# A change to a kernel

A Trainium2 kernel in raw Bass. Each change is traced through the code before it is run; then its result is given, and at the end why.

## The inputs

From the reference program:

~~~python
D_MODEL = 1024
BATCH = 1
SEQ = 256
DEPTH = 2
DEC_BATCH = 8
DEC_SEQ = 4
PAST_LEN = 2048
PAGE_SIZE = 128
RET_HEADS = 4
RET_DK = 64
RET_DV = 128
ML_HEADS = 4
ML_DH = 128
CONV_W = 4
RW_HEADS = 8
RW_DH = 64
RW_LORA_W = 64
RW_LORA_A = 64
RW_LORA_G = 128
RET_W = RET_HEADS * RET_DV
ML_W = ML_HEADS * ML_DH
RW_W = RW_HEADS * RW_DH
BRANCH_W = RET_W
N_BRANCH = 3
RW_COLS = 3 * RW_W + RW_LORA_W + RW_LORA_A + RW_LORA_G
IN_SPLITS = (RET_HEADS * RET_DK, RET_HEADS * RET_DK, RET_W, RET_W,
             ML_W, ML_W, ML_HEADS, ML_HEADS, ML_W,
             RW_COLS, N_BRANCH * D_MODEL)
RW_SPLITS = (RW_W, RW_W, RW_W, RW_LORA_W, RW_LORA_A, RW_LORA_G)
N_IN = sum(IN_SPLITS)
D_FF = 2816
N_EXPERTS = 8
TOP_K = 2
D_FF_EXPERT = 1408
N_DENSE = (DEPTH + 1) // 2
N_MOE = DEPTH // 2
CHUNK = 128
NORM_EPS = 1e-6
GN_EPS = 1e-5
RW_GN_EPS = 64e-5
ROPE_BASE = 10000.0
RW_DECAY_SCALE = 0.606531
kernel_name = 'hybrid_retention_mlstm_rwkv7_moe_step'
~~~

The reference program's inputs, by name, type and shape:

~~~text
x_prompt: float32 [1, 256, 1024]
x_sample: float32 [8, 4, 1024]
state_ret: float32 [2, 8, 4, 64, 128]
state_mlstm_C: float32 [2, 8, 4, 128, 128]
state_mlstm_n: float32 [2, 8, 4, 128]
state_mlstm_m: float32 [2, 8, 4]
state_mlstm_conv: float32 [2, 8, 3, 512]
state_rwkv: float32 [2, 8, 8, 64, 64]
state_rwkv_shift: float32 [2, 8, 1792]
norm_mix: float32 [2, 1024]
w_in: float32 [2, 1024, 7944]
ret_gn: float32 [2, 512]
ml_conv_w: float32 [2, 4, 512]
ml_conv_b: float32 [2, 512]
ml_wq: float32 [2, 4, 128, 128]
ml_wk: float32 [2, 4, 128, 128]
ml_bi: float32 [2, 4]
ml_bf: float32 [2, 4]
ml_gn: float32 [2, 512]
ml_skip: float32 [2, 512]
rw_mu: float32 [2, 1792]
rw_w0: float32 [2, 512]
rw_w2: float32 [2, 64, 512]
rw_a0: float32 [2, 512]
rw_a2: float32 [2, 64, 512]
rw_g2: float32 [2, 128, 512]
rw_kk: float32 [2, 512]
rw_ka: float32 [2, 512]
rw_rk: float32 [2, 512]
rw_gn_w: float32 [2, 512]
rw_gn_b: float32 [2, 512]
w_branch: float32 [2, 3, 512, 1024]
w_out: float32 [2, 1024, 1024]
norm_ffn: float32 [2, 1024]
ffn_w_gate: float32 [1, 1024, 2816]
ffn_w_up: float32 [1, 1024, 2816]
ffn_w_down: float32 [1, 2816, 1024]
moe_router: float32 [1, 1024, 8]
moe_w_gate: float32 [1, 8, 1024, 1408]
moe_w_up: float32 [1, 8, 1024, 1408]
moe_w_down: float32 [1, 8, 1408, 1024]
final_norm: float32 [1024]
~~~

## The kernel

This version passes the check below. Parts that the changes do not touch are left out, as marked.

~~~python
from contextlib import ExitStack
import concourse.bass as bass
import numpy as np
from concourse import mybir
F32 = mybir.dt.float32
ACT = mybir.ActivationFunctionType
ALU = mybir.AluOpType
AX_X = mybir.AxisListType.X
P = 128
DEPTH = 2
D = 1024
KT = D // P
# ... lines 13 to 51 left out
NJOIN = sum(LEVEL_GROUPS)
# ... lines 53 to 158 left out
def most_extra_passes():
    best = {0: 0}
    for rank, width in enumerate(WIDTHS):
        for spent, passes in list(best.items()):
            for extra, tokens in enumerate(range(width + 1, most_tokens(rank) + 1, LOOPW), 1):
# ... lines 164 to 167 left out
assert all(most_tokens(r) <= w + OVERS * LOOPW for r, w in enumerate(WIDTHS))
# ... lines 169 to 195 left out
    def __init__(self, sem, per_layer=1):
        self.sem, self.per = sem, per_layer
    def __call__(self, layer, k=1):
        return self.sem, layer * self.per + k
class Part:
    def __init__(self, whole, offset):
        self.sem, self.whole, self.offset = whole.sem, whole, offset
    def __call__(self, layer, k=1):
        return self.whole(layer, self.offset + k)
class Turns:
    def __init__(self):
        self.turn, self.used = 0, [0] * RING
    def take(self):
        s = self.turn % RING
        n = self.used[s]
        self.turn, self.used[s] = self.turn + 1, n + 1
        return s, n
    def pass_over(self, n):
        for _ in range(n):
            self.take()
    def last_use(self, s):
        return self.used[s]
    def loop(self, i, turns):
        inner = Turns()
        inner.turn = self.turn
        per = [0] * RING
        for k in range(turns):
            per[(self.turn + k) % RING] += 1
        inner.used = [self.used[s] + i * per[s] for s in range(RING)]
        return inner
    def after(self, passes, turns):
        for k in range(turns):
            self.used[(self.turn + k) % RING] += passes
        self.turn += passes * turns
HALF = T // 2
# ... lines 231 to 238 stand in the diff
FIRST_SLOT = [0 if u % 3 == 0 else 2 * (u % 3) for u in range(ND)]
FIRST_SLOT[-2:] = [2, 0]
ENDED = [0]
for _kind, _ in DENSE:
    ENDED.append(ENDED[-1] + (1 if _kind == "gu" else 2))
def before_in_slots(u):
    return max((v for v in range(u) if FIRST_SLOT[v] == FIRST_SLOT[u]), default=None)
def loads_into(u):
    n = 0
    for v in range(u + 1):
        if FIRST_SLOT[v] == FIRST_SLOT[u]:
            n += 2 if DENSE[v][0] == "down" and DENSE[v][1][0] == 1 else 1
    return n
def dense_loads(n):
    return loads_into(max(v for v in range(ND) if FIRST_SLOT[v] == n // 2 * 2))
def hidden_chunk(i):
    return 2 * i // 8
TOKENS_AT = [0] + [1 + DENSE.index(("gu", _end // 2 - 1)) for _, _end in CHUNKS]
def slab_spent(u, side):
    return STEP_AT[(1, 2) if DENSE[u][0] == "gu" and side == 0 else (1 if DENSE[u][0] == "gu" else side, 4)]
GROUPS = ([("mx", j) for j in range(4)] + [("mif", 0)] + [("mv", j) for j in range(5)] +
          [("rq", j) for j in range(2)] + [("rk", j) for j in range(2)] + [("rv", j) for j in range(5)] +
          [("mo", j) for j in range(4)] + [("rg", j) for j in range(4)] + [("zrw", j) for j in range(ZT)])
NG = len(GROUPS)
# ... lines 263 to 273 left out
assert sum(n for _, n in PLACES) == PRODUCTS * NEARLY_DONE, sum(n for _, n in PLACES)
def units_at(place, product):
    first = 0
# ... lines 277 to 281 left out
def through(kind):
    return 1 + max(n for n, g in enumerate(GROUPS) if g[0] == kind)
# ... lines 284 to 289 left out
NPROJ = sum(not piece_of(*g)[2] for g in GROUPS)
def seq4(ap):
    return ap.rearrange("p (b t) -> p b t", t=ST)
def build(nc, a, o):
    with ExitStack() as ctx:
        def sb(name, shape):
            return ctx.enter_context(nc.sbuf_tensor(name, shape, F32))
        def sig(name, per_layer=1):
            return Signal(ctx.enter_context(nc.semaphore(name)), per_layer)
# ... lines 299 to 301 left out
        ring = sb("ring", [P, RING, SLOT])
# ... lines 303 to 394 left out
        PL = at(25662, NP4, 4 + SB)
# ... lines 396 to 423 left out
        def dense_blocks(u, side):
            if DENSE[u][0] == "gu":
                o = SLOT // 2 * side
                return [dense_slot(u, m)[:, o + 512 * k:o + 512 * k + 512] for m in range(2) for k in range(2)]
            w = P * pairs_of(u)
            return [dense_slot(u, side)[:, w * n:w * n + w] for n in range(4)]
        def pairs_of(u):
            if DENSE[u][0] == "gu":
                return KT // 2
            first, end = CHUNKS[DENSE[u][1][0]]
            return (end - first) // 2
        def weight_sum(u, side, n):
            return WSUM[u % 2][side][:, n - 1, 0:P * pairs_of(u)]
        def part_rows(u, side):
            return PARTS[u % 2][:, 2 * side:2 * side + 2, :]
        def moving(u):
            if DENSE[u][0] == "gu":
                return xn, XT
            c = DENSE[u][1][0]
# ... lines 443 to 470 left out
        assert D + MB // TB * T <= LW["router"]
        pick_two = xn[:, 0:MB // TB, :]
        chosen = y_ret
        pcon = small(NPC)
        lg, top, gt, eq, cum, ex, pos, slot, sel1, sel2 = (small(3, NE) for _ in range(10))
        over = [small(3, NE) for _ in range(OVERS)]
        few, total, own = small(3), small(3), small(3)
        cnt, key, rank, place, width, blocks, upto, before, first, jump = (small(NE) for _ in range(10))
        beats, where = small(NE, NE), small(NE, NE)
        limit, more = small(OVERS, NE), small(OVERS, NE)
        order = small(PLAN_N)
        ended, begun = small(MAXEXTRA, NE), small(MAXEXTRA, NE)
        parts, q = small(4, 3, NE), small(4, 3)
        plan = ctx.enter_context(nc.sbuf_tensor("plan", [1, PLAN_N], mybir.dt.int32))
        def PCON(name, w, rows=P, off=0):
            return pcon[0:rows, PC[name] + off:PC[name] + off + w]
        slot_ld = [sig(f"slot_loaded{s}") for s in range(RING)]
        slot_fr = [sig(f"slab_used{s}") for s in range(RING)]
        ld_head, ld_con, ld_x, ld_lw, ld_hist = sig("ld_head"), sig("ld_con"), sig("ld_x"), sig("ld_lw"), sig("ld_hist")
        ld_c0, ld_n0, ld_ret, ld_rw = sig("ld_c0"), sig("ld_n0"), sig("ld_ret"), sig("ld_rw")
        st_ml, st_small, st_ret, st_rw, st_rws, st_y = (sig("st_ml"), sig("st_small"), sig("st_ret"), sig("st_rw"),
                                                             sig("st_rw_sample"), sig("st_y"))
        dch, ach = sig("vector_chain"), sig("scalar_chain")
        nm_sq, nm_sqv, nm_root, nm_xn = sig("nm_squares_scalar"), sig("nm_squares_vector"), sig("nm_root"), sig("nm_xn", 8)
# ... lines 495 to 502 stand in the diff
        ml_col, ml_colv = sig("ml_col"), sig("ml_colv")
        mqk_p, mqk_e, kdec_ok = sig("mqk_p", 11), sig("mqk_e", 11), sig("kdec_ok")
        ml_bc, ml_wl, ml_ex, ml_pw = sig("ml_bc", 4), sig("ml_wl", 4), sig("ml_ex", 4), sig("ml_pw", 4)
        ml_s = sig("ml_scores", 4)
        ml_nd, ml_ad, ml_h = sig("ml_nd", 4), sig("ml_ad", 4), sig("ml_h", 4)
        ml_cp, ml_cpe, ml_sc, ml_sca = sig("ml_cp"), sig("ml_cpe"), sig("ml_sc", 2), sig("ml_sca", 2)
        ml_zero, ml_samples, ml_sample_v = sig("ml_zero"), sig("ml_samples", 3), sig("ml_samples_vector", 3)
# ... lines 510 to 516 stand in the diff
            return hn_tensor.sem, 2 * q + 1
        def hn_spread(q):
            return hn_tensor.sem, 2 * q + 2
        r_tensor, r_vector, r_scalar = sig("retention_tensor", 12), sig("retention_vector", 8), sig("retention_scalar", 7)
        r_sw, r_kt, r_os, r_ot, r_sp, r_ss = (Part(r_tensor, k) for k in (0, 4, 7, 8, 9, 10))
        r_qr, r_ktd, r_pw = (Part(r_vector, k) for k in (0, 1, 4))
        r_sc, r_o, r_ssa = sig("r_sc", 4), sig("r_o", 4), sig("r_ssa", 2)
        r_oe, r_ose, r_ote, r_spe = (Part(r_scalar, k) for k in (0, 4, 5, 6))
        w_tensor, w_scalar, w_vector = sig("rwkv_tensor", 34), sig("rwkv_scalar", 23), sig("rwkv_vector", 24)
        w_lora, w_ss, w_bo, w_vt, w_g1, w_g2 = (Part(w_tensor, k) for k in (0, 12, 14, 16, 21, 31))
        w_thl, w_lorae, w_ssq, w_boe, w_E, w_vte = (Part(w_scalar, k) for k in (0, 1, 13, 14, 15, 18))
        w_zs, w_sq, w_kr, w_rk, w_kd, w_bd, w_F, w_pre, w_g1e, w_g2e, w_x0, w_km, w_umv = (Part(w_vector, k) for k in
                                                                          (0, 1, 2, 3, 4, 5, 6, 7, 8, 18, 21, 22, 23))
        w_zuv, rw_y, w_ob = sig("w_zero", 4), sig("rw_y"), sig("w_ob", 6)
        w_y, w_ye, w_p, w_pe = sig("w_y", NJOIN), sig("w_ye", NJOIN), sig("w_p", NJOIN), sig("w_pe", NJOIN)
        w_am0, w_am, w_xt = sig("w_first_mask"), sig("w_level_mask", len(LEVELS) - 1), sig("w_transposed", NJOIN)
        def join(m, g):
            return sum(LEVEL_GROUPS[:m]) + g + 1
        w_bt, w_bte = sig("w_bt", 5), sig("w_bte", 5)
        w_r, w_rn, w_u, w_ue, w_s, w_su = (sig("w_r", 5), sig("w_rn", 5), sig("w_u", 5), sig("w_ue", 5),
                                           sig("w_s", 4), sig("w_su", 4))
        w_oe = sig("w_oe", 6)
        w_bk, w_uma = sig("w_decayed_b", 2), sig("w_masked_scalar")
        w_st, w_sta = sig("w_st", 8), sig("w_sta", 8)
# ... lines 541 to 546 stand in the diff
        def part_copied(u, side, n):
            silus = sum(DENSE[v][0] == "gu" for v in range(u + (n == 4 and side == 1)))
            return d_copy.sem, 8 * u + 2 * (n - 1) + side + 1 + silus
# ... lines 550 to 556 stand in the diff
            return d_add.sem, 6 * u + 2 * n + side + 1
        def dense_loaded(u, side):
            return e_ld[FIRST_SLOT[u] + side].sem, 16 * loads_into(u)
        def expert_loads(k):
            return 16 * dense_loads(k) if k < 6 else 0
        def dense_x(k):
            return d_end.sem, ENDED[ND - 2] + k // 2 + 1
        rt_p, rt_v = sig("route_tensor", 4), sig("route_vector", 7)
        rt_part, rt_lg, rt_pos, rt_ct = (Part(rt_p, k) for k in range(4))
        rt_lp, rt_e, rt_sel, plan_ok, rt_q, rt_cr, extra_ok = (Part(rt_v, k) for k in range(7))
        rt_zero = sig("route_zero")
        rt_ex, rt_bc, rt_cha, rt_chd = sig("rt_ex"), sig("rt_bc"), sig("chosen_scalar"), sig("chosen_vector")
        xt_p, xt_a, xt_d = sig("xt_p"), sig("xt_a"), sig("xt_d")
        picked, in_ok, out_ok = sig("pick_chain"), sig("pick_in_ok"), sig("pick_out_ok")
        ga_p, ga_a, ga_d = sig("gather_p"), sig("gather_a"), sig("gather_d")
        e_ld = [sig(f"expert_slab_loaded{s}") for s in range(ETURNS)]
        e_used, e_gate, e_silu, e_hid = sig("expert_slab_used"), sig("expert_gate"), sig("expert_silu"), sig("expert_hidden")
        yg_a, yg_d = sig("yg_a"), sig("yg_d")
        sc_p, sc_e = sig("scatter_p"), sig("scatter_e")
        TOK = ((0, P), (P, P), (TP, TS))
        def vector_squares(n):
            if n == 3:
                return (0, KT - 1)
            return tuple(range(0, KT // 2) if n == 0 else range(KT - 1, KT))
        def square_done(n, k):
            mine = vector_squares(n)
            if k in mine:
                return nm_sqv.sem, sum(len(vector_squares(i)) + 1 for i in range(n)) + mine.index(k) + 1
            others = [i for i in range(KT) if i not in mine]
            return nm_sq.sem, sum(KT - len(vector_squares(i)) for i in range(n)) + others.index(k) + 1
        def rstd_done(n):
            return nm_sqv.sem, sum(len(vector_squares(i)) + 1 for i in range(n + 1))
        def norm_bank(n):
            return 0 if n == 3 else 4
        def sum_bank(n):
            return (3, 0, 3, 5, 4)[n]
        block = ctx.enter_context(nc.Block())
        @block.sync
        def _(sp):
            turns = Turns()
            def load(turns, src, width):
                s, n = turns.take()
                if not isinstance(n, int) or n > 0:
                    sp.wait_ge(slot_fr[s].sem, n)
                sp.dma_start(ring[:, s, 0:width], src).then_inc(slot_ld[s].sem, 16)
            def dense_load(u):
                kind, which = DENSE[u]
# ... lines 604 to 610 stand in the diff
                        sp.wait_ge(slot_fr[s].sem, turns.last_use(s))
                    to = dense_slot(u, side)
                    if kind == "gu":
                        sp.dma_start(to, a["gu"][2 * which + side]).then_inc(e_ld[n].sem, 16)
                        continue
                    (first, end), d = CHUNKS[which[0]], 4 * which[1] + 2 * side
                    to = to[:, 0:2 * P * (end - first)].rearrange("p (d n) -> p d n", d=2)
                    for e in range(2):
                        f0, f1 = max(first, FT * e), min(end, FT * e + FT)
                        if f0 < f1:
                            src = a["down"][KT * e + d:KT * e + d + 2, :, P * (f0 - FT * e):P * (f1 - FT * e)]
                            sp.dma_start(to[:, :, P * (f0 - first):P * (f1 - first)], src.rearrange("d p n -> p d n"))\
                                .then_inc(e_ld[n].sem, 16)
            sp.dma_start(X[:, 0:KT // 2, :], a["x"][:, 0:KT // 2, :]).then_inc(ld_head.sem, 16)
            sp.dma_start(X[:, KT // 2:, :], a["x"][:, KT // 2:, :]).then_inc(ld_x.sem, 16)
            for l in range(DEPTH):
                if l > 0:
                    sp.wait_ge(*x_mix(l - 1, 8))
                    sp.wait_ge(*nm_xn(2 * l - 1, KT))
                for k in range(len(EARLY)):
                    if l > 0 and k < RING:
                        u = max(v for v in range(ND) if FIRST_SLOT[v] == 2 + k // 2 * 2)
                        sp.wait_ge(d_prod.sem, len(STEPS) * u + slab_spent(u, k % 2))
                    load(turns, a["mix"][l, k], SLOT)
                    if k == 1:
                        sp.dma_start(lw[:, :], a["lw"][l]).then_inc(ld_lw.sem, 16)
                    if l == 0 and k == RING - 1:
                        sp.dma_start(gate_bias[:, :], a["bias"]).then_inc(ld_con.sem, 16)
                        sp.dma_start(m0[:, :, :], a["m0"]).then_inc(ld_con.sem, 16)
                        sp.dma_start(con[:, CON_HEAD:], a["con"][:, CON_HEAD:]).then_inc(ld_con.sem, 16)
                rounds = len(UNITS) // 4 - 1
                with sp.Fori(0, rounds) as j:
                    inner = turns.loop(j, 4)
                    for k in range(4):
                        slab = a["mix"][l, bass.ds(j * 4 + (len(EARLY) + k), 1), :, 0:12 * P]
                        load(inner, slab.rearrange("a p n -> p (a n)"), 12 * P)
                turns.after(rounds, 4)
                def first_expert(slabs):
                    for k in slabs:
                        src = a["egu"][k] if k < FT else a["edown"][k - FT, :, 0:D * len(DOWN[k - FT])]
                        sp.dma_start(eslab(k), src).then_inc(e_ld[k].sem, 16)
                sp.wait_ge(*w_sta(l, 8))
                for q in range(2):
                    r = slice(CH * q, CH * q + CH)
                    sp.dma_start(o["rw_s"][l, r, :, :, CH * q:CH * q + CH], S0_rw[r]).then_inc(st_rws.sem, 16)
                if l > 0:
                    sp.wait_ge(*rw_y(l))
                    sp.wait_ge(st_rw.sem, 32 * (l + 1))
                    sp.wait_ge(st_rws.sem, 32 * (l + 1))
                    sp.dma_start(pcon, a["pcon"]).then_inc(ld_con.sem, 16)
# ... lines 661 to 664 left out
                if l == 0:
                    sp.wait_ge(*rw_y(l))
# ... lines 667 to 671 left out
                if l == 0:
                    for u in range(1, ND):
                        dense_load(u)
                    continue
                def expert(p, e):
                    for k in range(ETURNS):
                        sp.wait_ge(e_used.sem, p * ETURNS + (k + 1 - ETURNS))
                        if isinstance(p, int):
                            j = (k - IN_FLIGHT) % ETURNS
                            sp.wait_ge(e_ld[j].sem, p * 16 + (16 if k >= IN_FLIGHT else 0) + expert_loads(j))
# ... lines 682 to 686 left out
                        sp.dma_start(eslab(k)[:, 0:width], src.rearrange("a p n -> p (a n)")).then_inc(e_ld[k].sem, 16)
                for _ in range(RING):
                    s, n = turns.take()
                    sp.wait_ge(slot_fr[s].sem, n)
                    first_expert([s])
                sp.wait_ge(*nm_ms(2 * l + 1))
                first_expert([*range(RING, FREE), ETURNS - 1])
                sp.wait_ge(*plan_ok(0))
                for p in range(1, FIXED):
                    expert(p, sp.value_load(plan[0:1, p:p + 1], min_val=0, max_val=NE - 1))
                sp.wait_ge(*extra_ok(0))
                npass = sp.value_load(plan[0:1, PLAN_N - 1:PLAN_N], min_val=1, max_val=1 + MAXEXTRA)
                with sp.Fori(0, npass) as i:
                    expert(i + FIXED, sp.value_load(plan[0:1, bass.ds(i + FIXED, 1)], min_val=0, max_val=NE - 1))
            for k, n in ((0, 4), (4, 2), (6, 1), (7, 1)):
                sp.wait_ge(*nm_xn(2 * DEPTH, k + n))
                sp.dma_start(o["y"][:, k:k + n, :], xn[:, k:k + n, :]).then_inc(st_y.sem, 16)
            sp.wait_ge(st_y.sem, 64)
        @block.tensor
        def _(pe):
# ... lines 707 to 731 left out
            def groups(l, first, end):
                for n in range(first, end):
# ... lines 734 to 737 left out
                    if kind == "mif":
                        pe.wait_ge(*if_beside(l))
# ... lines 740 to 742 left out
                        last.then_inc(if_part.sem, 1)
# ... lines 744 to 750 left out
                    for k in range(KT):
                        if n == AFTER_IF and k == 4:
                            pe.wait_ge(ld_con.sem, 48)
                            pe.wait_ge(*if_copy(l))
# ... lines 755 to 806 left out
            def mlstm_qk(l):
                pe.wait_ge(*xc_ok(l))
# ... lines 809 to 830 left out
            def sample_scores(l):
                for h in range(NH):
                    for v, src in enumerate((rows[0:NH, 0, TP:T], rows[0:NH, 3, TP:T], arow[0:NH, :], rows[0:NH, 2, TP:T])):
# ... lines 834 to 882 left out
            def mlstm_state(l):
# ... lines 884 to 896 left out
                for g in range(2):
                    pe.wait_ge(*(ml_sca(l) if g else ml_cpe(l)))
                    if not g:
                        pe.wait_ge(*ml_out(l))
# ... lines 901 to 1156 left out
            def rwkv_sample_state(l, g):
                pe.wait_ge(*(w_umv, w_uma)[g](l))
                for j in range(NP4):
# ... lines 1160 to 1163 left out
                    if g == 1:
                        pe.wait_ge(*w_sta(l, j + 1))
# ... lines 1166 to 1209 left out
            def closing(l):
                pe.wait_ge(*u_sig(l, NEARLY_DONE))
                pe.wait_ge(*w_sta(l, 8))
                base = 24 * l + NEARLY_DONE
                with pe.Fori(0, 2) as i:
# ... lines 1215 to 1222 left out
                    pe.wait_ge(*rw_y(l))
# ... lines 1224 to 1239 left out
            def route():
# ... lines 1241 to 1247 left out
                for k in vector_squares(3):
                    pe.wait_ge(*square_done(3, k))
                    for i, (c0, m) in enumerate(TOK):
# ... lines 1251 to 1253 left out
                def token_tiles(first, end):
                    for n in range(first, end):
# ... lines 1256 to 1263 left out
                for i, (c0, m) in enumerate(TOK):
# ... lines 1265 to 1275 left out
            def choices():
                pe.wait_ge(*rt_q(0))
                for i, (c0, m) in enumerate(TOK):
                    last = pe.transpose(ps[0:4, 6, c0:c0 + m], q[0:m, :, i], C("ident", m, m))
                last.then_inc(rt_ct.sem, 1)
            def broadcast_choices():
                pe.wait_ge(*rt_cr(0))
                for v, bank in enumerate((7, 4, 5, 6)):
# ... lines 1284 to 1346 left out
            def down(p, blocks):
                for k, tiles in enumerate(DOWN):
                    slab_ = loaded(p, FT + k)
                    for t, f in enumerate(tiles):
# ... lines 1351 to 1375 left out
            def feed_forward():
                tok = 0
                for u, (kind, which) in enumerate(DENSE):
                    first_of = kind == "gu" and which == 0 or kind == "down" and which[1] == 0
                    for side, product in STEPS:
                        a11, a12, a21, a22 = dense_blocks(u, side)
                        whole, sums = moving(u)
                        n, low, high = pairs_of(u), slice(0, HALF), slice(HALF, T)
                        if product == 1:
                            if u > 0:
                                pe.wait_ge(*part_copied(u - 1, side, 4))
                            for m in range(2):
                                if kind == "gu" or m == side:
                                    pe.wait_ge(*dense_loaded(u, m))
                            if kind == "down" and first_of and side == 0:
                                pe.wait_ge(d_end.sem, ENDED[1 + max(v for v in range(u) if DENSE[v][0] == "gu" and
                                                                    hidden_chunk(DENSE[v][1]) == which[0])])
# ... lines 1393 to 1398 left out
                        if product in (6, 5, 7, 3):
                            pe.wait_ge(*weights_summed(u, side, {6: 2, 5: 1, 7: 3, 3: 4}[product]))
# ... lines 1401 to 1404 left out
                        for k in range(n):
# ... lines 1406 to 1408 left out
                            left, right = {
                                1: (a11[:, c], whole[:, k, low]),
                                2: (a12[:, c], whole[:, n + k, low]),
                                3: (weight_sum(u, side, 4)[:, c], whole[:, n + k, high]),
                                4: (a22[:, c], sums[:, 3, k, :]),
                                5: (weight_sum(u, side, 1)[:, c], sums[:, 0, k, :]),
                                6: (weight_sum(u, side, 2)[:, c], sums[:, 1, k, :]),
                                7: (weight_sum(u, side, 3)[:, c], sums[:, 2, k, :]),
# ... lines 1417 to 1421 left out
                pe.wait_ge(*part_copied(ND - 1, 1, 4))
                pe.wait_ge(*part_added(ND - 1, 1, 2))
            pe.wait_ge(ld_head.sem, 32)
            for l in range(DEPTH):
# ... lines 1426 to 1472 left out
                pe.wait_ge(*w_sta(l, 6))
# ... lines 1474 to 1487 left out
        def _(act):
# ... lines 1489 to 1495 left out
            def norm(n, npass=None):
                if n % 2 == 1:
                    act.wait_ge(st_rw.sem, 32 * (n // 2 + 1))
                    act.wait_ge(st_rws.sem, 32 * (n // 2 + 1))
# ... lines 1500 to 1526 left out
            def projections(l, first, end):
                for n in range(first, end):
# ... lines 1529 to 1533 left out
                    if kind == "mif":
                        act.wait_ge(*if_part(l))
                        A(rows[:, 2, :], ps[:, n % 4, 0:T], ACT.Copy).then_inc(if_copy.sem, 1)
                    if is_last:
                        act.wait_ge(slot_fr[current[1]].sem, current[2] + 1)
                    else:
                        act.wait_ge(*proj(l, sum(not piece_of(*g)[2] for g in GROUPS[:n + 1])))
# ... lines 1541 to 1627 left out
            def rwkv_prepare(l):
# ... lines 1629 to 1636 left out
                for j in range(4):
                    act.wait_ge(*w_lora(l, 2 * j + 2))
                    for q, (to, bias) in enumerate(((rw_lw, "w0"), (rw_a, "a0"))):
# ... lines 1640 to 1699 left out
            def unit_gates(l, place, first=0, end=None):
                for u in units_at(place, KT)[first:end]:
# ... lines 1702 to 1713 left out
            def feed_forward():
                for u, (kind, _) in enumerate(DENSE):
                    rows_ = [part_rows(u, side) for side in range(2)]
                    def copy(side, n):
                        act.wait_ge(*product_done(u, side, (1, 6, 7, 4)[n - 1]))
                        to = (rows_[side][:, 0, 0:HALF], rows_[side][:, 0, HALF:T], rows_[side][:, 1, HALF:T],
                              rows_[side][:, 1, 0:HALF])[n - 1]
                        A(to, ps[:, dense_bank(side, 1), 0:HALF], ACT.Silu if n == 4 and side == 0 and kind == "gu" else ACT.Copy)\
# ... lines 1722 to 1728 left out
                    if kind == "gu":
# ... lines 1730 to 1779 left out
            for l in range(DEPTH):
                norm(2 * l)
                projections(l, 0, AT_CONV)
                act.wait_ge(*conv_acc(l))
                A(xc, xc, ACT.Silu).then_inc(xc_ok.sem, 1)
# ... lines 1785 to 1812 left out
        def _(dve):
# ... lines 1814 to 1816 left out
            MUL, ADD, SUB, MAX, MIN = ALU.mult, ALU.add, ALU.subtract, ALU.max, ALU.min
# ... lines 1818 to 1823 left out
            def end(ap, n):
# ... lines 1825 to 1880 left out
            def conv(l):
                for j in range(4):
# ... lines 1883 to 1885 left out
                    if j == 1:
                        dve.wait_ge(ld_lw.sem, 16 * (l + 1))
                        w = lw[:, LW["if"]:LW["if"] + KT * IF].rearrange("p (k c) -> p k c", k=KT)
                        dve.tensor_copy(w[:, :, NH:2 * NH], w[:, :, TS:TS + NH]).then_inc(if_beside.sem, 1)
# ... lines 1890 to 1902 left out
                last.then_inc(conv_acc.sem, 1)
# ... lines 1904 to 1908 left out
                conv_out_ok(l)
            def conv_out_ok(l):
                dve.sem_inc(co_ok.sem, 1)
            def mlstm_gates(l):
# ... lines 1913 to 1925 left out
                m0b = end(m0[:, l, :], ST)
# ... lines 1927 to 1940 left out
            def mlstm_keys(l):
                dve.wait_ge(*mqk_e(l, 11))
                for i in range(2):
                    v = mkt[:, i, :].rearrange("p (h e) -> p h e", h=NH)
                    last = TT(v, v, end(gwc[:, 8 * i + 4:8 * i + 8], P), MUL)
# ... lines 1946 to 1948 left out
                TT(nqs.rearrange("p h (b t) -> p h b t", t=ST), q, end(n0.rearrange("p (b h) -> p h b", b=SB), ST), MUL)
                dve.wait_ge(*ml_zero(l))
                dve.tensor_copy(mqm.rearrange("p h (b x) -> p h b x", b=SB)[:, :, :, 0:ST], q).then_inc(ml_qm.sem, 1)
            def mlstm_head(l, h):
# ... lines 1953 to 1969 left out
                if h == 1:
                    link(TSC(kts, kts, gs[:, 1:2], None, MUL))
                    TT(kbm, mid(kts, SB), end(C("bmask", SB), P), MUL).then_inc(ml_kb.sem, 1)
# ... lines 1973 to 1985 left out
            def mlstm_state(l):
                link(TT(n_out[:, NH:], n0, aL.rearrange("p b h -> p (b h)"), MUL))
                dve.wait_ge(*ml_cpe(l))
                TT(n_out[:, NH:], n_out[:, NH:], ps[:, 5, 8:8 + SB * NH], ADD).then_inc(ml_out.sem, 1)
# ... lines 1990 to 2006 left out
            def retention(l):
# ... lines 2008 to 2017 left out
                for i in range(2):
# ... lines 2019 to 2021 left out
                    TT(dst, src, end(C("kdec", NH, P, NH * i), DK), MUL).then_inc(r_ktd.sem, 1)
                dve.wait_ge(*r_kt(l, 3))
                TT(rkbm, mid(ps[:, 6, 0:DK], SB), end(C("kdec_s", SB), DK), MUL)
# ... lines 2025 to 2044 left out
            def rwkv_prepare(l):
# ... lines 2046 to 2050 left out
                dve.sem_inc(so_ok.sem, 1)
# ... lines 2052 to 2179 left out
            def rwkv_chunks(l):
# ... lines 2181 to 2184 left out
                def decay(g):
                    t = S0_rw[:, 4 * g:4 * g + 4, :, :]
                    return TT(t, t, end(PL[:, :, 4 + 4 * g:8 + 4 * g].rearrange("p j b -> p b j"), CH), MUL)
                for c in range(NC - 1):
# ... lines 2189 to 2196 left out
                    TT(S_rw, src if c == 0 else S_rw, end(PL[:, :, c], CH), MUL).then_inc(w_su.sem, 1)
# ... lines 2198 to 2208 left out
                for g in range(2):
                    for j in range(NP4):
                        dve.wait_ge(*w_st(l, 4 * g + j + 1))
                        t = S0_rw[:, 4 * g:4 * g + 4, j, :]
                        TT(t, t, ps[:, SAMPLE_BANK[j], 256 * g:256 * g + 256].rearrange("p (b v) -> p b v", b=4), ADD)\
                            .then_inc(w_sta.sem, 1)
            def rwkv_finish(l):
# ... lines 2216 to 2222 left out
                TT(y_rw[:, :, :], rw_o, rw_g, MUL).then_inc(rw_y.sem, 1)
            def unit_sums(l, place, first=0, end=None):
                for u in units_at(place, PRODUCTS)[first:end]:
# ... lines 2226 to 2235 left out
            def closing(l):
# ... lines 2237 to 2244 left out
                        dve.wait_ge(u_mul.sem, i * 4 + (base + k + 1))
                        m = mixed[:, bass.ds(i * 4 + k, 1), :].rearrange("p a n -> p (a n)")
                        TT(m, m, gates[:, k, :], ADD).then_inc(u_add.sem, 1)
                turns.after(2, 4)
                if l == 1:
                    dve.wait_ge(st_rw.sem, 32 * (l + 1))
                    dve.wait_ge(st_rws.sem, 32 * (l + 1))
                for d in range(KT):
                    if l == 1 and d == 1:
                        dve.wait_ge(*x_mix(l, 1))
                        link(TT(norm_sq[:, 0, :], X[:, 0, :], X[:, 0, :], MUL))
                    if l == 1 and d > 1:
                        dve.wait_ge(*square_done(3, d - 1))
                        last = TT(norm_sq[:, 0, :], norm_sq[:, 0, :], norm_sq[:, d - 1, :], ADD)
                        if d < KT - 1:
                            link(last)
                        else:
                            last.then_inc(nm_sqv.sem, 1)
                    if d % 2 == 0:
                        s, used = turns.take()
                        dve.wait_ge(*f_out(l, d // 2 + 1))
                    else:
                        dve.wait_ge(slot_fr[s].sem, used + 1)
                    TT(X[:, d, :], X[:, d, :], ps[:, 6 + d % 2, 0:T], ADD).then_inc(x_mix.sem, 1)
                    if l == 0 and d == 0:
# ... lines 2270 to 2276 stand in the diff
                link(dve.memset(lg, 0.0))
                dve.wait_ge(*rt_part(0))
                dve.tensor_copy(gate[:, 0, :], ps[:, 6, 0:T]).then_inc(rt_lp.sem, 1)
                dve.wait_ge(*nm_root(3))
                dve.reciprocal(rstd[:, 0:2], rstd[:, 0:2])
                dve.reciprocal(rstd[0:TS, 2:3], rstd[0:TS, 2:3]).then_inc(nm_sqv.sem, 1)
                dve.wait_ge(*rstd_done(3))
                dve.wait_ge(*rt_lg(0))
                TT(lg[:, 0:2, :], ps[:, 7, 0:16].rearrange("p (i e) -> p i e", i=2), end(rstd[:, 0:2], NE), MUL)
                link(TSC(lg[0:TS, 2, :], ps[0:TS, 7, 16:24], rstd[0:TS, 2:3], None, MUL))
                for i in range(3):
                    last = dve.max(top[:, i, :], lg[:, i, :])
                link(last)
                v1 = top[:, :, 1:2].broadcast_to([P, 3, NE])
                TT(gt, lg, v1, ALU.is_gt)
                TT(eq, lg, v1, ALU.is_equal)
                link(TT(ex, lg, top[:, :, 0:1].broadcast_to([P, 3, NE]), SUB))
                dve.sem_inc(rt_e.sem, 1)
                for i in range(3):
                    dve.tensor_tensor_scan(cum[:, i, :], eq[:, i, :], eq[:, i, :], 0.0, ADD, ALU.bypass)
                link(dve.reduce_sum(few, gt, AX_X))
                link(TSC(few, few, -1.0, 2.0, MUL, ADD))
                link(TT(cum, cum, end(few, NE), ALU.is_le))
                link(TT(eq, eq, cum, MUL))
                link(TT(gt, gt, eq, ADD))
                dve.wait_ge(ld_con.sem, 64)
                link(TT(gt, gt, end(PCON("valid", 3), NE), MUL))
# ... lines 2304 to 2324 left out
                link(TT(ex, ex, end(total, NE), MUL))
# ... lines 2326 to 2328 left out
                link(TT(beats, mid(key, NE), end(key, NE), ALU.is_gt))
                link(dve.reduce_sum(rank, beats, AX_X))
                link(TT(where, mid(rank, NE), end(PCON("ranks", NE), NE), ALU.is_equal))
# ... lines 2332 to 2340 left out
                link(TT(limit, mid(width, OVERS), end(PCON("steps", OVERS), NE), ADD))
# ... lines 2342 to 2359 left out
            def extra_passes():
                def choices(t):
                    return mid(t[0:1, :], MAXEXTRA), end(PCON("extras", MAXEXTRA, 1), NE)
# ... lines 2363 to 2436 left out
                for p in range(FIXED):
                    expert(p, PASSES[p], token_blocks(p), PASSES[p + 1], p == 0)
                    if p < FIXED - 1:
                        gathered(p + 1, PASSES[p + 1])
                    downed(p, token_blocks(p))
                npass = dve.value_load(plan[0:1, PLAN_N - 1:PLAN_N], min_val=1, max_val=1 + MAXEXTRA)
                with dve.Fori(0, npass) as i:
                    gathered(i + FIXED, LOOPW)
                    expert(i + FIXED, LOOPW, token_blocks(FIXED), LOOPW, False)
                    downed(i + FIXED, token_blocks(FIXED))
                for e in range(2):
                    scattered(npass + (FIXED - 1), e, LAST_BANK[e])
                return npass
            def token_sums(count, whole, sums, n):
                low, high = slice(0, HALF), slice(HALF, T)
                b11, b12, b21, b22 = (whole[:, r, c] for r in (slice(0, n), slice(n, 2 * n)) for c in (low, high))
                t1, t2, t3, t4 = (sums[:, i, 0:n, :] for i in range(4))
                if count == 0:
                    dve.wait_ge(*nm_xn(1, KT // 2))
                TT(t1, b12, b11, SUB).then_inc(d_sum.sem, 1)
                if count == 0:
                    dve.wait_ge(*nm_xn(1, KT))
                dve.wait_ge(*tokens_summed(count, 1))
                TT(t2, b22, t1, SUB).then_inc(d_sum.sem, 1)
                TT(t3, b22, b12, SUB).then_inc(d_sum.sem, 1)
# ... lines 2462 to 2468 stand in the diff
                        for m in range(2):
                            if DENSE[u][0] == "gu" or m == side:
                                dve.wait_ge(*dense_loaded(u, m))
                        last = TT(s1, a21, a22, ADD)
                    elif n == 2:
                        dve.wait_ge(*weights_summed(u, side, 1))
                        last = TT(s2, s1, a11, SUB)
                    elif n == 3:
                        last = TT(s3, a11, a21, SUB)
                    else:
                        dve.wait_ge(*weights_summed(u, side, 2))
                        last = TT(s4, a12, s2, SUB)
                    last.then_inc(d_sum.sem, 1)
            def add_part(u, side, n):
                row, cols, bank, product = ((0, slice(0, HALF), 2, 2), (1, slice(HALF, T), 4, 5), (0, slice(HALF, T), 4, 3))[n]
                dve.wait_ge(*part_copied(u, side, (1, 3, 2)[n]))
                dve.wait_ge(*product_done(u, side, product))
                t = part_rows(u, side)[:, row, cols]
                TT(t, t, ps[:, bank + side, 0:HALF], ADD).then_inc(d_add.sem, 1)
            def end_unit(u):
                kind, which = DENSE[u]
                dve.wait_ge(*part_copied(u, 1, 4))
                dve.wait_ge(*part_added(u, 1, 2))
                if kind == "gu":
                    dve.wait_ge(*silu_done(u))
                    c = hidden_chunk(which)
                    f = 2 * which - CHUNKS[c][0]
                    TT(HID[c % 2][:, f:f + 2, :], part_rows(u, 0), part_rows(u, 1), MUL).then_inc(d_end.sem, 1)
                    if 2 * which + 2 == CHUNKS[c][1]:
                        dve.wait_ge(d_end.sem, ENDED[u + 1])
                        token_sums(c + 1, HID[c % 2], HIDT[c % 2], (CHUNKS[c][1] - CHUNKS[c][0]) // 2)
                    return
                if which[0] > 0:
                    dve.wait_ge(d_end.sem, ENDED[1 + DENSE.index(("down", (which[0] - 1, which[1])))])
                for side in range(2):
                    d = 4 * which[1] + 2 * side
                    TT(X[:, d:d + 2, :], X[:, d:d + 2, :], part_rows(u, side), ADD).then_inc(d_end.sem, 1)
            def feed_forward():
                token_sums(0, xn, XT, KT // 2)
                for u in range(ND):
                    if u > 0:
                        end_unit(u - 1)
# ... lines 2511 to 2523 stand in the diff
            dve.wait_ge(ld_head.sem, 32)
            for l in range(DEPTH):
                turns.pass_over(len(EARLY))
                norm(2 * l)
                histories(l)
                conv(l)
                mlstm_gates(l)
                mlstm_keys(l)
                for h in range(NH):
                    mlstm_head(l, h)
                mlstm_state(l)
                head_norm(3 * l, ml_o, ml_sq, lambda: mlstm_finish(l))
                dve.wait_ge(*hn_y(l, 1))
                retention(l)
                head_norm(3 * l + 1, ret_o, ret_sq, lambda: retention_finish(l))
                dve.wait_ge(*hn_y(l, 2))
                rwkv_prepare(l)
                rwkv_gram(l)
                rwkv_invert(l)
                rwkv_chunks(l)
                head_norm(3 * l + 2, rw_o, rw_sq, lambda: rwkv_finish(l))
                closing(l)
                if l == 0:
                    norm(2 * l + 1)
                    feed_forward()
                else:
                    route()
                    npass = experts()
# ... lines 2552 to 2559 stand in the diff
                pool.dma_start(prev[:, :], a["prev"][l]).then_inc(ld_hist.sem, 16)
                pool.memset(mqm, 0.0)
                pool.memset(qdm, 0.0).then_inc(ml_zero.sem, 1)
                pool.wait_ge(*co_ok(l))
                pool.dma_start(C0, a["C"][l]).then_inc(ld_c0.sem, 16)
                pool.dma_start(n0, a["n"][l]).then_inc(ld_n0.sem, 16)
                pool.dma_start(o["conv"][l], conv_out[:, :, :]).then_inc(st_small.sem, 16)
                pool.wait_ge(*ml_sca(l, 2))
                pool.wait_ge(*ml_out(l))
                pool.wait_ge(*ml_cpe(l))
                pool.dma_start(o["m"][l], m_out[:, :]).then_inc(st_ml.sem, 16)
                pool.dma_start(o["n"][l], n_out[:, :]).then_inc(st_ml.sem, 16)
                pool.dma_start(o["C_p"][l], Cp).then_inc(st_ml.sem, 16)
                pool.dma_start(o["C_s"][l], C0).then_inc(st_ml.sem, 16)
                pool.wait_ge(*hn_y(l, 1))
                pool.dma_start(dec, a["dec"].rearrange("p (h w) -> p h w", h=NH)).then_inc(ld_ret.sem, 16)
                pool.dma_start(S0_ret, a["ret"][l]).then_inc(ld_ret.sem, 16)
                pool.wait_ge(*r_spe(l))
                pool.dma_start(o["ret_p"][l], Sp_ret).then_inc(st_ret.sem, 16)
                pool.wait_ge(*r_ssa(l, 2))
                pool.dma_start(o["ret_s"][l], S0_ret).then_inc(st_ret.sem, 16)
                pool.wait_ge(*hn_y(l, 2))
                pool.wait_ge(st_ml.sem, 64 * (l + 1))
                pool.wait_ge(st_ret.sem, 32 * (l + 1))
                pool.memset(UV[0:CH, :, :], 0.0).then_inc(w_zuv.sem, 1)
                pool.wait_ge(*w_zuv(l, 1))
                pool.memset(UV[CH:P, NC - 1, :], 0.0).then_inc(w_zuv.sem, 1)
                for k, t in enumerate((BK, KR)):
# ... lines 2588 to 2590 left out
                pool.wait_ge(*so_ok(l))
# ... lines 2592 to 2603 left out
                for q in range(2):
                    r = slice(CH * q, CH * q + CH)
                    pool.dma_start(o["rw_p"][l, r, :, CH * q:CH * q + CH], S_rw[r]).then_inc(st_rw.sem, 16)
# ... lines 2607 to 2609 left out
            for s, n in ((st_small, 32), (st_ml, 64), (st_ret, 32), (st_rw, 32), (st_rws, 32)):
                pool.wait_ge(s.sem, n * DEPTH)
def kernel(**inputs):
# ... lines 2613 to 2636 left out
    first = {"rq": 0, "rk": 256, "rv": 512, "rg": 1024, "mx": 1536, "mv": 2048, "mo": 2568, "zrw": 3080}
# ... lines 2638 to 2640 left out
    for n, (kind, j) in enumerate(EARLY + UNITS + OUTS):
# ... lines 2642 to 2654 left out
    arrays["gu"] = _np.concatenate([cut(half(f["ffn_w_gate"], 1)), cut(half(f["ffn_w_up"], 1))], 2)
# ... lines 2656 to 2660 left out
    for k, tiles in enumerate(DOWN):
# ... lines 2662 to 2706 left out
~~~

## The check

Each version is built for the chip and then run in the instruction-level simulator with its race detector on. The run must end, and the outputs must be finite and agree with the reference within bounds. A version can fail by a data race, a semaphore race, a deadlock, NaN or inf, wrong values, a read of memory that it has not written, or a refusal by the build. The simulator fills memory that was never written with NaN and refuses most reads of bytes that still belong to an earlier tile. The race detector takes semaphore waits and drains, with what follows from them, as order. Queue order serves between TensorE's matmuls and transposes, except in the row-tile case below; on another engine it does not order a compute instruction's write after an earlier compute instruction's read, whatever the distance. It also counts as data races, when nothing orders them, two engines on one PSUM bank and 32-partition quadrant, reads included; two matmuls from different row tiles of one tiling mode into one bank and quadrant; and two Pool instructions in which different Q7 cores both read or both write the same 16 partitions, the cores being counted from each operand's start partition. A wait on an engine's compute instruction covers its earlier compute instructions. Most reads of SBUF or PSUM bytes last written under another tensor's name are refused, padding included.

## Change 1, to the kernel above

~~~diff
--- before.py
+++ after.py
@@ -231,8 +231,8 @@
 CHUNKS = ((0, 8), (8, 16), (16, 2 * FT))
 STEPS = ((0, 1), (1, 1), (0, 2), (0, 6), (1, 2), (1, 6), (0, 5), (0, 7), (1, 5), (1, 7), (0, 4), (0, 3), (1, 4), (1, 3))
 STEP_AT = {step: n + 1 for n, step in enumerate(STEPS)}
-SUM_STEPS = ((0, 1), (1, 1), (0, 3), (0, 2), (1, 2), (1, 3), (0, 4), (1, 4))
-SUM_AT = {step: n + 1 for n, step in enumerate(SUM_STEPS)}
+SUM_STEPS = (1, 3, 2, 4)
+SUM_AT = {n: i + 1 for i, n in enumerate(SUM_STEPS)}
 DENSE = ([("gu", i) for i in range(5)] + [("down", (0, c)) for c in range(2)] + [("gu", i) for i in range(5, FT)] +
          [("down", (c, i)) for c in (1, 2) for i in range(2)])
 ND = len(DENSE)
@@ -495,8 +495,9 @@
         nm_tensor, nm_gain = sig("nm_tensor", 2), sig("nm_gained", KT)
         nm_ms, nm_bc = (Part(nm_tensor, k) for k in range(2))
         proj, evac = sig("proj", NPROJ), sig("evac", NG)
-        if_part, if_copy, if_beside = sig("if_parts"), sig("if_parts_copied"), sig("if_side_by_side")
-        conv_acc, xc_ok = sig("conv_acc"), sig("xc_ok")
+        if_part, if_copy = sig("if_parts"), sig("if_parts_copied")
+        conv_v, xc_ok = sig("conv_vector", 4), sig("xc_ok")
+        if_beside, conv_acc, co_ok, so_ok = (Part(conv_v, k) for k in range(4))
         gate_v, gate_s = sig("gate_rows_vector", 2), sig("gate_rows_scalar", 3)
         u_abs, lf_ok = Part(gate_v, 0), Part(gate_v, 1)
         u_exp, gr_ok, er_ok = Part(gate_s, 0), Part(gate_s, 1), Part(gate_s, 2)
@@ -510,7 +511,7 @@
         ml_sa, ml_sv, ml_st = (Part(ml_samples, k) for k in range(3))
         ml_qm, ml_so, ml_kb = (Part(ml_sample_v, k) for k in (0, 2, 1))
         ml_oe = sig("ml_sample_out")
-        ml_out, co_ok, so_ok = sig("ml_out"), sig("conv_out_ok"), sig("shift_out_ok")
+        ml_out = sig("ml_out")
         hn_c, hn_s, hn_x, hn_y = sig("hn_c", 12), sig("hn_s", 12), sig("hn_x", 12), sig("hn_y", 3)
         hn_tensor, hn_q, hn_r, hn_used = sig("hn_tensor", 6), sig("hn_root", 3), sig("hn_reciprocal", 3), sig("hn_used")
         def hn_sum(q):
@@ -541,6 +542,7 @@
         u_gate, u_sig, u_mul, u_add = sig("unit_gate", 24), sig("unit_sigmoid", 24), sig("unit_product", 24), sig("unit_sum", 24)
         f_out, x_mix = sig("f_out", 4), sig("x_mix", 8)
         d_prod, d_copy = sig("dense_product"), sig("dense_part_copied")
+        d_pool = sig("dense_pool_sum")
         d_sum, d_add, d_end = sig("dense_sum"), sig("dense_part_added"), sig("dense_unit_ended")
         def product_done(u, side, product):
             return d_prod.sem, len(STEPS) * u + STEP_AT[side, product]
@@ -550,7 +552,9 @@
         def silu_done(u):
             return d_copy.sem, part_copied(u, 0, 4)[1] + 1
         def weights_summed(u, side, n):
-            return d_sum.sem, len(SUM_STEPS) * u + SUM_AT[side, n] + 4 * sum(v < u for v in TOKENS_AT)
+            if side == 1:
+                return d_pool.sem, len(SUM_STEPS) * u + SUM_AT[n]
+            return d_sum.sem, len(SUM_STEPS) * u + SUM_AT[n] + 4 * sum(v < u for v in TOKENS_AT)
         def tokens_summed(count, n):
             return d_sum.sem, len(SUM_STEPS) * (TOKENS_AT[count] + 1) + 4 * count + n
         def part_added(u, side, n):
@@ -604,7 +608,8 @@
                 for side in range(2):
                     n, last = FIRST_SLOT[u] + side, before_in_slots(u)
                     if last is not None:
-                        sp.wait_ge(*weights_summed(last, 1, 4))
+                        for m in range(2):
+                            sp.wait_ge(*weights_summed(last, m, 4))
                         sp.wait_ge(d_prod.sem, len(STEPS) * last + slab_spent(last, side))
                     elif n >= 2:
                         s = RING_AT[n - 2]
@@ -2270,7 +2275,7 @@
                         dve.wait_ge(st_rw.sem, 32)
                         dve.wait_ge(st_rws.sem, 32)
                     if l == 0 and d < 4:
-                        weight_sums(0, 2 * d, 2 * d + 2)
+                        weight_sums(0, d, d + 1)
             def route():
                 dve.wait_ge(*x_mix(1, KT))
                 TT(norm_sq[:, KT - 1, :], X[:, KT - 1, :], X[:, KT - 1, :], MUL).then_inc(nm_sqv.sem, 1)
@@ -2462,7 +2467,8 @@
                 dve.wait_ge(*tokens_summed(count, 2))
                 TT(t4, b21, t2, SUB).then_inc(d_sum.sem, 1)
             def weight_sums(u, first, end):
-                for side, n in SUM_STEPS[first:end]:
+                for n in SUM_STEPS[first:end]:
+                    side = 0
                     a11, a12, a21, a22 = dense_blocks(u, side)
                     s1, s2, s3, s4 = (weight_sum(u, side, i) for i in range(1, 5))
                     if n == 1:
@@ -2511,13 +2517,13 @@
                     add_part(u, 0, 0)
                     add_part(u, 1, 0)
                     if u + 1 < ND:
-                        weight_sums(u + 1, 0, 4)
+                        weight_sums(u + 1, 0, 2)
                     add_part(u, 0, 1)
                     if u + 1 < ND:
-                        weight_sums(u + 1, 4, 6)
+                        weight_sums(u + 1, 2, 3)
                     add_part(u, 1, 1)
                     if u + 1 < ND:
-                        weight_sums(u + 1, 6, 8)
+                        weight_sums(u + 1, 3, 4)
                     add_part(u, 0, 2)
                     add_part(u, 1, 2)
                 end_unit(ND - 1)
@@ -2552,8 +2558,28 @@
             norm(2 * DEPTH, npass)
         @block.gpsimd
         def _(pool):
+            def weight_sums(u):
+                a11, a12, a21, a22 = dense_blocks(u, 1)
+                s1, s2, s3, s4 = (weight_sum(u, 1, i) for i in range(1, 5))
+                for m in range(2):
+                    if DENSE[u][0] == "gu" or m == 1:
+                        pool.wait_ge(*dense_loaded(u, m))
+                if u >= 2:
+                    pool.wait_ge(*product_done(u - 2, 1, 3))
+                pool.tensor_tensor(s1, a21, a22, ALU.add).then_inc(d_pool.sem, 1)
+                pool.tensor_tensor(s3, a11, a21, ALU.subtract).then_inc(d_pool.sem, 1)
+                pool.wait_ge(*weights_summed(u, 1, 1))
+                pool.tensor_tensor(s2, s1, a11, ALU.subtract).then_inc(d_pool.sem, 1)
+                pool.wait_ge(*weights_summed(u, 1, 2))
+                pool.tensor_tensor(s4, a12, s2, ALU.subtract).then_inc(d_pool.sem, 1)
             for l in range(DEPTH):
                 if l > 0:
+                    pool.wait_ge(*rw_y(l - 1))
+                    pool.wait_ge(*w_sta(l - 1, 8))
+                    pool.wait_ge(st_rw.sem, 32)
+                    pool.wait_ge(st_rws.sem, 32)
+                    for u in range(ND):
+                        weight_sums(u)
                     pool.wait_ge(*dense_x(KT - 1))
                     pool.wait_ge(*w_zs(l - 1))
                 pool.dma_start(hist[:, :], a["hist"][l]).then_inc(ld_hist.sem, 16)
~~~

### Trace

**Step 1. Hunks in order.**
- `SUM_STEPS` becomes (1, 3, 2, 4), four per unit. `SUM_AT` = {1:1, 3:2, 2:3, 4:4}.
- `if_beside, conv_acc, co_ok, so_ok` become Parts 0 to 3 of one semaphore, `conv_v`, with 4 per layer.
- New semaphore `d_pool`.
- `weights_summed` for side 1 points at `d_pool`; side 0 stays on `d_sum`.
- `dense_load` in SP waits on `weights_summed(last, m, 4)` for both sides.
- The DVE closing calls `weight_sums(0, d, d + 1)`.
- The DVE `weight_sums` does side 0 only, and `feed_forward` slices it 0:2, 2:3, 3:4.
- Pool gains `weight_sums(u)` for side 1, all `ND` units, at the start of its layer 1 pass. It reads dense slots and writes `WSUM[u % 2][1]`.

**Step 2. Merged `conv_v`.** The values in layer l are 4l+1 (`if_beside`), 4l+2 (`conv_acc`), 4l+3 (`co_ok`), 4l+4 (`so_ok`). All four increments are on DVE in that program order: j == 1 in `conv`, `last.then_inc(conv_acc.sem, 1)`, then `sem_inc(co_ok.sem, 1)` in `conv_out_ok`, then `sem_inc(so_ok.sem, 1)` in `rwkv_prepare`. The question is whether a `sem_inc`, which the sequencer handles, can overtake the `conv_acc` increment. The Trainium skill (PSUM page) says that an increment on a sequencer instruction is not a completion signal. Lines 1904 to 1908 between the two are left out. `co_ok` already released the Pool's DMA of `conv_out`, so a completed wait on DVE is needed there. That wait is unseen, and the printed lines show no fault.

**Step 3. `d_pool` counts.** Pool issues s1, s3, s2, s4, each adding 1: 4u+1, 4u+2, 4u+3, 4u+4. `weights_summed(u, 1, 1)` = 4u+1 is s1, which s2 reads; `weights_summed(u, 1, 2)` = 4u+3 is s2, which s4 reads. Unit 0 gives 1..4, unit 8 gives 33..36, unit 16 gives 65..68. The counts agree with the waits.

**Step 4. `d_sum` counts.** DVE adds 4 per unit plus 4 per `token_sums`. `tokens_summed(0, 1)` = 4·1 + 1 = 5: unit 0's four sums in closing (d = 0..3), then t1. For unit 1, `weights_summed(1, 0, 1)` = 4 + 1 + 4 = 9, after t1..t4. That is consistent. Within side 0, s2 waits on s1 and s4 on s2.

**Step 5. Operands on Pool.** `tensor_tensor` takes fp32 SBUF operands on 128 partitions from partition 0, with no PSUM. Each Q7 core keeps its own 16 partitions. The sums also wait where one reads another. This is legal.

**Step 6. Reuse of `WSUM[u % 2][1]`.** For u ≥ 2 Pool waits on `product_done(u - 2, 1, 3)`, step 14, the last step of unit u−2. PE's product (1,3) itself waits for `weights_summed(u - 2, 1, 4)`, so Pool's own older read of s2 by s4 is covered too. Closed by that `pool.wait_ge`.

**Step 7. Reloading dense slots inside layer 0.** With FT = 11, DENSE has 5 + 2 + 6 + 4 = 17 units. Before `dense_load(u)` writes, SP waits on both `weights_summed(last, m, 4)`, and then on `slab_spent`. For u = 16 (FIRST_SLOT 0), last = 12. For u = 15 (FIRST_SLOT 2), last = 13. For u = 14 (FIRST_SLOT 4), last = 11. Those reads by Pool are covered.

**Step 8. The other writer of those slots.** The ring is also refilled by the layer 1 `mix` loads: `u = max(v for v in range(ND) if FIRST_SLOT[v] == 2 + k // 2 * 2)` and then only `sp.wait_ge(d_prod.sem, len(STEPS) * u + slab_spent(u, k % 2))`. The diff leaves this alone. Does it cover Pool's reads?
- k = 0: u = 15, a "down" unit, side 0: `STEP_AT[(0, 4)]` = 11, so `d_prod` ≥ 221. Side 0's sums are on DVE.
- k = 1: u = 15, side 1: `STEP_AT[(1, 4)]` = 13, so `d_prod` ≥ 223.
- k = 2, 3: u = 14, values up to 209, already passed, so all 14 steps of unit 14 are done, its (1,3) included.

The case to follow is k = 1. It overwrites `dense_slot(15, 1)`. For "down", w = 128·3 = 384, and a12 is columns 384 to 767 of that slot. Pool's s4 for unit 15, `pool.tensor_tensor(s4, a12, s2, ALU.subtract)`, reads those bytes and raises `d_pool` to 64.

**Step 9. What 223 implies about `d_pool`.** In unit 15 PE waits on `weights_summed(15, 1, ...)` at product 6 (value 63), 5 (61) and 7 (62). Product (1,4), step 13, is not in `(6, 5, 7, 3)` and reads a22 and token sums. The wait for 64 stands at product (1,3), step 14, after 223 has been posted. So PE proves only 63.

Could another path prove 64? The ACT copies wait on products. `add_part` on DVE waits on copies and products; the DVE `weight_sums(16)` waits on side 0 only. SP's own dense waits stop at unit 13 for those slots. SP's `slot_fr` wait counts earlier uses of the ring, and `x_mix` and `nm_xn` at the layer's head are older than the dense units. None mentions Pool's s4 of unit 15.

**Step 10. Why the old form held.** DVE made (1,4) of unit 15 during unit 14's loop trip, before `add_part(15, ...)`. Any PE or ACT wait on unit 15's `part_added` would cover it through DVE order. Lines 1393 to 1398, where PE would wait on such additions, are left out, but they could prove DVE's progress and not Pool's unless they named `d_pool`, and `weights_summed` is called in the printed line for products 6, 5, 7, 3.

The result is a DMA write to a ring slot and a Pool read of it with nothing between them.

**Step 11. Early start on Pool.** Pool begins unit 0 after `rw_y(0)`, `w_sta(0, 8)`, `st_rw` and `st_rws`, while the old DVE sums stood after the first `x_mix` of closing. Whether `WSUM[0][1]` overlays something that closing still uses is in left-out lines. It is a second possible race, undecided here.

**Step 12. Deadlock.** Pool's sums need loads, Pool's own layer 0 instructions, the four waits named in step 11 and PE products of u−2; PE's side 1 of u needs Pool's u. There is no cycle. Pool's `hist` load waits on `dense_x` as before.

**Step 13. Weighing.** The sums are numerically the same, so wrong values are not expected from the arithmetic. The expected first failure is a data race: SP's layer 1 `mix` load k = 1 against Pool's s4 of unit 15, side 1. The order is missing whatever the timing, and a detector that goes by waits should report it. A possible overlay race in layer 0's closing would fall in the same class. The residual doubt is an unseen wait in the omitted PE lines.

Verdict before the run: it fails with a data race (chance of passing: 14 in 100).

### Result

The version failed with a data race.

~~~text
RaceCondition: Single-core race (core 0)
WRITE(ring) without proper synchronization with prior op READ(ring) which is Pool instruction #97, but this WRITE is only synchronized with Pool instructions through #96. The current op is SDMA packets on HWDGE queue of SP (qSPDynamicHW) engines 0,1,2,3,4,5,6,7,8,9,10,11,12,13,14,15 (#94 on engine 0).
Prior Instruction I-16931 :  PL TensorTensor wait:S[dense_pool_sum]>=63 out=[dt.float32@arena_set+21930:[[26900, 128], [1, 384]]] in=[dt.float32@ring_set+384:[[8192, 128], [1, 384]], dt.float32@arena_set+20906:[[26900, 128], [1, 384]]] op=AluOpType.subtract  update:S[dense_pool_sum]++1
Current Instruction I-290 :  SP DMACopy wait:S[slab_used0]>=12 out=[dt.float32@ring_set:[[8192, 128], [1, 2048]]] in=[dt.float32@in_mix_set+12582912:[[2048, 128], [1, 2048]]] queue=qSPDynamicHW mode=Copy oob_is_err=True cce_op=AluOpType.bypass single_packet=False ant_dge_precooked=True  update:S[slot_loaded0]+=16
~~~

## Trying a fix

Steps 8 and 9 found it: Pool #97, waiting `dense_pool_sum`>=63, is s4 of unit 15, side 1, reading ring columns 384 to 767; the write is likely load k = 1, whose `d_prod` wait proves Pool only through #96. SP must wait for that side's fourth sum.

~~~diff
--- before.py
+++ after.py
@@ -636,4 +636,5 @@
                     if l > 0 and k < RING:
                         u = max(v for v in range(ND) if FIRST_SLOT[v] == 2 + k // 2 * 2)
+                        sp.wait_ge(*weights_summed(u, k % 2, 4))
                         sp.wait_ge(d_prod.sem, len(STEPS) * u + slab_spent(u, k % 2))
                     load(turns, a["mix"][l, k], SLOT)
~~~

For k = 1 the new wait is `d_pool` at 64, the increment of the racing read. Units 14 and 15 are both "down", so each slot is read only by its own side's sums. All dense loads are issued before these waits, so no cycle appears. The overlay doubt of step 11 concerns earlier accesses, which the run likely already went past. What remains is a fault in layer 1 that this one hid. Chance of passing: 84 in 100.

The patched version passed the check.

The run confirms that SP's missing wait was the only fault the check found; the patched version was not run on a chip. Only k = 1 needed the wait. The failing version had already got past k = 0, and for k = 2 and 3 `d_prod` at 223 already covers unit 14. The patch cures the fault and leaves side 1's sums on Pool. Its forecast about step 11 rested partly on left-out lines.

## Why change 1 failed

The check's own rule decides the case: between an engine's compute instruction and a DMA, the race detector takes only waits and drains, with what follows from them, as order. A slab may be refilled once the last reader on each engine that reads it is proven done.

Before the change s4 ran on DVE ahead of `add_part(15, ...)`. Likely a PE wait on those additions, in left-out lines, carried the order to SP through `d_prod`.

A chip would be exposed too. The Trainium skill's architecture page calls unsynchronized concurrent access to the same memory a real hazard, and a late s4 would read `mix` data as weights.

The trace in hindsight. Step 9 decided it, by showing that `d_prod` at 223 leaves the last Pool sum of unit 15 unproven. A recount agrees with the trace: 17 units, steps 11, 13 and 14, values 221, 223 and 209, `d_sum` 5 and 9. Step 10 rested on left-out PE lines for the old protection. Step 2 left the `co_ok` order open, and step 11 the overlay of `WSUM[0][1]`. The patched version keeps both and passes, so the simulator found no race there. That settles nothing for the chip.

To carry over. When reads of a reused buffer move to another engine, list every later writer of the buffer, including those in the next layer, and check that each one is ordered, by its own waits or by what follows from earlier ones, after the last moved read of its bytes, not just after the read before it.
